# A change to a kernel

A Trainium2 kernel in raw Bass. Each change is traced through the code before it is run; then its result is given, and at the end why.

## The inputs

From the reference program:

~~~python
D_MODEL = 1024
BATCH = 1
SEQ = 1024
DEPTH = 2
CHUNK = 64
HEAD_DIM = 64
A_HEADS = 8
A_LEFT_CHUNKS = 8
A_BAND = (A_LEFT_CHUNKS + 1) * CHUNK
A_MAX_REL = 128
A_WIDTH = A_HEADS * HEAD_DIM
B_HEADS = 8
B_KV_HEADS = 2
B_WINDOW = 128
B_LEFT_CHUNKS = B_WINDOW // CHUNK - 1
B_BAND = (B_LEFT_CHUNKS + 1) * CHUNK
B_WIDTH = B_HEADS * HEAD_DIM
B_KV_WIDTH = B_KV_HEADS * HEAD_DIM
D_FF = ((8 * D_MODEL // 3 + 255) // 256) * 256
ROPE_THETA = 10000.0
EPS = 1e-6
NEG_INF = -1e30
IN_WIDTH = 3 * A_WIDTH + B_WIDTH + 2 * B_KV_WIDTH + 2 * D_MODEL
kernel_name = "hybrid_chunk_relbias_swa_sink_gated"
_drawn_inputs = setup_inputs
def setup_inputs(seed: int = 0) -> dict:
    key = jax.random.key(seed)
    ks = jax.random.split(key, 14)
    f32 = jnp.float32
    nrm = lambda k, shape, sc: jax.random.normal(k, shape, f32) * sc
    return {
        "x": nrm(ks[0], (BATCH, SEQ, D_MODEL), 1.0),
        "g_mix": 1.0 + nrm(ks[1], (DEPTH, D_MODEL), 0.02),
        "w_in": nrm(ks[2], (DEPTH, D_MODEL, IN_WIDTH), D_MODEL ** -0.5),
        "b_gate": nrm(ks[3], (DEPTH, 2 * D_MODEL), 0.01),
        "rel_table": nrm(ks[4], (DEPTH, 2 * A_MAX_REL + 1, A_HEADS), 0.5),
        "sinks": nrm(ks[5], (DEPTH, B_HEADS), 0.5),
        "w_branch_a": nrm(ks[6], (DEPTH, A_WIDTH, D_MODEL), A_WIDTH ** -0.5),
        "w_branch_b": nrm(ks[7], (DEPTH, B_WIDTH, D_MODEL), B_WIDTH ** -0.5),
        "w_out": nrm(ks[8], (DEPTH, D_MODEL, D_MODEL), D_MODEL ** -0.5),
        "g_ffn": 1.0 + nrm(ks[9], (DEPTH, D_MODEL), 0.02),
        "w_gate_up": nrm(ks[10], (DEPTH, D_MODEL, 2 * D_FF), D_MODEL ** -0.5),
        "w_down": nrm(ks[11], (DEPTH, D_FF, D_MODEL), D_FF ** -0.5),
        "g_final": 1.0 + nrm(ks[12], (D_MODEL,), 0.02),
    }
def setup_inputs(seed=0):
    import zlib
    import numpy as np
    out = dict(_drawn_inputs(seed))
    spreads = {}
    factors = {'g_mix': 8.0, 'b_gate': 8.0, 'sinks': 8.0, 'g_ffn': 2.674, 'g_final': 2.888}
    for name, (base, spread) in spreads.items():
        noise = np.random.default_rng([zlib.crc32(name.encode()), seed]).standard_normal(out[name].shape)
        drawn = base * np.exp(spread * noise) if base else spread * noise
        out[name] = __import__('jax').numpy.asarray(drawn.astype(out[name].dtype))
    for name, factor in factors.items():
        out[name] = (out[name] * factor).astype(out[name].dtype)
    return out
~~~

## The kernel

This version passes the check below. Parts that the changes do not touch are left out, as marked.

~~~python
from contextlib import ExitStack
import concourse.bass as bass
from concourse import mybir
F32 = mybir.dt.float32
F32R = mybir.dt.float32r
ALU = mybir.AluOpType
ACT = mybir.ActivationFunctionType
P = 128
SEQ = 1024
D = 1024
DEPTH = 2
KT = D // P
HALF = 512
NHALF = SEQ // HALF
CHUNK = 64
HD = 64
HEADS = 8
FIRST_PIECE = 2 * P
LAG = 4
NPROBS = 3
NSTAT = 8
GROUPS = 4
NBLK = SEQ // P
A_BLOCKS = 5
A_COLS = A_BLOCKS * P
# ... lines 26 to 28 left out
FF_TILES = D_FF // P
FF_A, FF_B = 6, 5
FF_PIECES = FF_TILES // (FF_A + FF_B)
XK = KT // 2
PAIRS = FF_TILES // 2
PRODUCTS = 7
# ... lines 35 to 41 left out
UP_ORDER = tuple((q, i) for i in UP_FIRST for q in range(2)) + tuple((q, i) for q in range(2, FF_TILES) for i in range(PRODUCTS))
# ... lines 43 to 47 left out
RING_USES = tuple(len(range(r, STEPS, RING_STEPS)) for r in range(RING_STEPS))
OUT_PARTS = ((0, 0, 4), (0, 4, 8), (1, 0, 3), (1, 3, 6), (1, 6, 8))
EPS = 1e-6
NEG = -1e30
PROJ_TILES = 2 + 4 * GROUPS
# ... lines 53 to 78 stand in the diff
    return i % 2, i // 2
def bank_of_half(hh):
    return hh % 4 if hh < HEAD_HALVES else hh % 2
def h_slot(k):
    return (k + XK) % KT
def up_place(q, i):
    return 2 * UP_FIRST.index(i) + q if q < 2 else PRODUCTS * q + i
def take_place(q, i):
    j = UP_TAKES.index(i)
# ... lines 88 to 104 left out
def build(nc, x_t, w_lin, w_gu, w_dn_a, w_dn_b, gains, gate_bias, rel, sink_in, rope_in, consts_in, out_t):
    ctx = ExitStack()
    with ctx:
        def sem(name):
            return ctx.enter_context(nc.semaphore(name))
        KB = 1024
        arena = ctx.enter_context(nc.sbuf_tensor("arena", [P, 207 * 256 + 128], F32))
        base = 16512
        def at(name, shape, dtype, offset):
            return nc.alloc_sbuf_tensor_at(name, shape, dtype, offset=base + offset)
        H, X, R = 0, 64 * KB, 96 * KB
        RING, TAB = R + 72 * KB, R + 96 * KB
        h_hi = at("h_hi", [P, KT, SEQ], F32R, H)
# ... lines 118 to 139 stand in the diff
        op_at = [KB * k for k in (0, 16, 32, 144, 128, 112, 96)]
        op_hi = [at(f"op_hi{i}", [P, XK, HALF], F32R, op_at[i]) for i in range(PRODUCTS)]
# ... lines 142 to 148 left out
        first_sum, second_sum, third_sum = (at(n, [P, HALF], F32, TAB + 2 * KB * i)
                                            for i, n in enumerate(("first_sum", "second_sum", "third_sum")))
        ff_block = [at(f"ff_block{i}", [P, HALF], F32, (TAB + 6 * KB, X, X + 2 * KB, X + 4 * KB)[i]) for i in range(4)]
# ... lines 152 to 169 left out
        rope = at("rope", [P, 2, SEQ], F32, TAB)
# ... lines 171 to 182 left out
        def bank(b):
            return ps[:, b, :]
# ... lines 185 to 190 left out
        v_ps = bank(7)
# ... lines 192 to 201 left out
        tile_used = sem("tile_used")
        proj_done = sem("proj_done")
# ... lines 204 to 210 stand in the diff
        rope_step = sem("rope_step")
        rope_ready = sem("rope_ready")
        v_staged = sem("v_staged")
        v_turned = sem("v_turned")
        v_ready = sem("v_ready")
        rel_loaded = sem("rel_loaded")
        masks_made = sem("masks_made")
        scores_done = sem("scores_done")
        scores_free = sem("scores_free")
        sink_max = sem("sink_max")
        max_ready = sem("max_ready")
        turned = sem("turned")
        turned_ready = sem("turned_ready")
        head_done = sem("head_done")
# ... lines 225 to 227 left out
        total_ready = sem("total_ready")
# ... lines 229 to 236 left out
        rstd_ready = sem("rstd_ready")
# ... lines 238 to 309 left out
        def _(sp):
            sp.dma_start(gain[:, :, :], gains).then_inc(gain_loaded, 16)
            def load(slot, src, t):
                sp.wait_ge(tile_ready, t + 1)
                kt = src.shape[1] // P
                sp.dma_start(w_raw[slot][:, 0:kt, :].rearrange("p k n -> p (k n)"), src).then_inc(tile_loaded[slot], 16)
# ... lines 316 to 334 left out
            def load_dn(L, i, pr):
                piece, half = ((0, 0), (0, 1), (1, 0), (1, 1))[i]
                whole, k = (w_dn_a, pr) if pr < FF_A else (w_dn_b, pr - FF_A)
                first = (L * FF_PIECES + piece) * KT + half * XK
                src = whole[bass.ds(first, XK)][:, :, k * P:(k + 1) * P].rearrange("m p n -> p m n")
# ... lines 340 to 346 left out
            def load_act(L, st):
                i, pr = divmod(st, PAIRS)
                wait_apart(sp, ff_kept[i], 16 * (L * PAIRS + pr + 1))
                if st < RING_STEPS:
                    sp.wait_ge(up_split, (L + 1) * UP_STEPS)
                else:
                    sp.wait_ge(step_done, L * STEPS + st - RING_STEPS + 1)
                sp.dma_start(act_raw[st % RING_STEPS][:, :], ff_dram[i, pr]).then_inc(act_loaded[st % RING_STEPS], 16)
            def load_x(L, k, half):
                if k == 0 and half == 0:
                    for kept in x_kept:
                        wait_apart(sp, kept, 32 * (L + 1))
                    for kept in x_kept_late:
                        wait_apart(sp, kept, 16 * (L + 1))
                    for kept in ff_kept:
                        wait_apart(sp, kept, 16 * PAIRS * (L + 1))
# ... lines 363 to 369 stand in the diff
                    load(n % 2, w_lin[L * LIN_TILES + LIN_TILES - KT + OUT_ORDER[n]], L * TILES + LIN_TILES - KT + n)
                load_up(L, 0)
# ... lines 372 to 418 left out
        def _(pe):
# ... lines 420 to 427 left out
            def tokens(half):
                return slice(half * HALF, (half + 1) * HALF)
# ... lines 430 to 445 left out
            def last_columns(half):
                if half == 0:
                    pe.wait_ge(last_added, 3 * XK)
                    pe.wait_ge(x_new, 8 * DEPTH + 4)
                    for b in range(XK):
                        mm = pe.matmul(bank(5)[:, b:b + 1], last_sum[:, b * P:(b + 1) * P], ones[:, :], start=True, stop=True)
                else:
                    pe.wait_ge(rstd_ready, 2 * DEPTH + 1)
                    for part in range(XK + 1):
                        if part > 0:
                            pe.wait_ge(last_squared, 3 * XK + part)
                        src = last_sum[:, HALF:SEQ] if part == 0 else last_sq[part + 1][:, :]
                        for b in range(XK):
                            mm = pe.matmul(bank(XK + b)[:, 0:1], src[:, b * P:(b + 1) * P], ones[:, :], start=part == 0, stop=part == XK)
                mm.then_inc(col_done, 1)
            def last_spread(half):
                pe.wait_ge(rstd_col_ready, 2 * DEPTH + half + 1)
                for b in range(XK):
                    mm = pe.matmul(bank(6 + half)[:, b * P:(b + 1) * P], rstd_col[:, XK * half + b:XK * half + b + 1].to_broadcast([P, P]),
                                   ident[:, :], start=True, stop=True)
                mm.then_inc(rstd_done, 1)
            def emptied(L, hh):
                kind, _, _, n = kind_of_half(hh)
                if kind in ("qa", "ka"):
                    pe.wait_ge(plain_staged, L * PLAINS + n + 1)
                elif kind in ("va", "vb"):
                    pe.wait_ge(v_staged, L * VALUES + n + 1)
                else:
                    pe.wait_ge(rope_step, 2 * (L * ROPES + n) + 1)
            def proj_step(L, hh, k):
                t, half = divmod(hh, NHALF)
                b, slot = bank_of_half(hh), t % 2
                if k == 0:
# ... lines 479 to 485 stand in the diff
                    pe.wait_ge(x_new, 8 * L + 5 + hh)
                j = TILE_ORDER[k]
                mm = three(bank(b), slot, j, h_hi[:, h_slot(j), tokens(half)], h_lo[:, h_slot(j), tokens(half)], k == 0, k == KT - 1,
                           (hh, k) == (2, KT - LAG) or half == 0 and k == 0 and hh != 2)
                if k == KT - 1:
                    mm.then_inc(proj_done, 1)
            def turn_values(L, hh):
                _, _, half, n = kind_of_half(hh)
                pe.wait_ge(v_staged, L * VALUES + n + 1)
                if n > 0:
                    pe.wait_ge(v_ready, L * VALUES + n)
                for j in range(4):
                    mm = pe.transpose(v_ps[:, j * P:(j + 1) * P], stage[:, j * P:(j + 1) * P], ident[:, :])
# ... lines 499 to 524 stand in the diff
                pe.wait_ge(softened, L * UNITS + u + 1)
                if u > 0:
# ... lines 527 to 529 left out
                nb = key_blocks(mixer, p)
                first = 0 if mixer == "A" else 2 - nb
                for j in range(nb):
                    mm = pe.transpose(t_ps[:, j * P:(j + 1) * P], probs[u % NPROBS][:, (first + j) * P:(first + j + 1) * P],
                                      ident[:, :])
                mm.then_inc(turned, 1)
# ... lines 536 to 544 stand in the diff
                    mm = pe.matmul(o_ps, probs_t[u % 2][:, j * P:(j + 1) * P], v[:, p + 1 - nb + j, e * HD:(e + 1) * HD],
                                   start=(j == 0), stop=(j == nb - 1))
                mm.then_inc(head_done, 1)
            def turn_pair(L, u):
# ... lines 549 to 553 left out
                pe.transpose(p_ps, o_tok[:, u // 2 % 2, :], ident[:, :]).then_inc(pair_turned, 1)
            def gate_step(L, i, k):
                which, half = divmod(i, 2)
                if k == 0:
                    if half == 0:
                        pe.wait_ge(tile_ready, L * TILES + PROJ_TILES + which + 3)
                    if i < 2:
                        emptied(L, PROJ_HALVES - 2 + i)
                    else:
                        pe.wait_ge(logit_ready, L * 4 * KT + i - 1)
                mm = three(bank(i % 2), which, k, h_hi[:, h_slot(k), tokens(half)], h_lo[:, h_slot(k), tokens(half)], k == 0, k == KT - 1,
                           half == 0 and k == 0)
# ... lines 566 to 572 stand in the diff
                        proj_step(L, 1, k)
                    if k == KT:
                        sum_columns(2 * L)
                    if k >= LAG:
                        proj_step(L, 2, k - LAG)
                        proj_step(L, 3, k - LAG)
                    if k == KT + 1:
                        spread_rstd(2 * L)
# ... lines 581 to 613 stand in the diff
                    for half in range(NHALF):
                        pe.wait_ge(logit_ready, L * 4 * KT + 4 * n + 2 * half + which - 3)
                        for k in range(KT):
                            mm = three(bank(2 * which + half), (slot + which) % 2, k, h_hi[:, h_slot(k), tokens(half)],
                                       h_lo[:, h_slot(k), tokens(half)], k == 0, k == KT - 1, half == 0 and k == 0)
                        mm.then_inc(gate_done, 1)
            def branches(L, n, t, slot):
                pe.wait_ge(o_ready, (L + 1) * KT)
                pe.wait_ge(tile_ready, t + 3)
                for half in range(NHALF):
                    pe.wait_ge(mix_ready, L * NHALF * KT + NHALF * n + half + 1)
                    for which in range(2):
                        for k in range(KT // 2):
                            mm = three(bank(4 + 2 * half + which), slot, 4 * which + k, o_hi[:, 4 * which + k, tokens(half)],
# ... lines 628 to 630 left out
            def project_out(L, n, s, first):
                pe.wait_ge(tile_ready, L * TILES + PROJ_TILES + 3 * KT + n + 3)
                for half in range(NHALF):
                    pe.wait_ge(x_mid, L * NHALF * KT + NHALF * n + half + 1)
                    for k in range(KT):
                        if first:
                            pe.wait_ge(m_ready, L * MIX_PARTS + k + 1 + (half if k == KT - 1 else 0))
                        mm = three(bank(2 * s + half), s, k, o_hi[:, k, tokens(half)], o_lo[:, k, tokens(half)],
# ... lines 639 to 719 left out
        def _(act):
            def tokens(half):
                return slice(half * HALF, (half + 1) * HALF)
# ... lines 723 to 729 left out
            def take_tile(n, i, total):
# ... lines 731 to 735 left out
                if i == KT - 1:
                    act.activation(h_hi[:, h_slot(k), :], x_sb[:, k, :], ACT.Copy, scale=gain_of(n, k)).then_inc(h_hi_ready, 1)
            def rms(n):
                act.wait_ge(col_done, n + 1)
                act.activation(rms_col[:, :], bank(5)[:, 0:NBLK], ACT.Sqrt, bias=eps[:, :], scale=1.0 / D).then_inc(rms_ready, 1)
            def take_rstd(n):
                act.wait_ge(rstd_done, n + 1)
                act.activation(rstd[:, :], flat[:, 6 * HALF:8 * HALF], ACT.Copy).then_inc(rstd_ready, 1)
            def load_rel(L, g):
                for e in range(2):
                    for r in range(2):
                        rows, cols = slice(r * 64, r * 64 + 64), slice(r * 64, r * 64 + 9 * CHUNK)
                        act.dma_start(rel_sb[rows, e, cols], rel[L * HEADS + 2 * g + e, rows, cols]).then_inc(rel_loaded, 16)
# ... lines 749 to 800 stand in the diff
                act.wait_ge(max_ready, L * UNITS + u + 1)
                st = stat[:, u % NSTAT, :]
                buf = probs[u % NPROBS]
                if mixer == "B":
                    act.activation(st[:, 4:5], st[:, 2:3], ACT.Exp)
                act.activation(buf[:, c0:c1], buf[:, c0:c1], ACT.Exp, bias=st[:, 1:2], accum_out=st[:, 3:4]).then_inc(softened, 1)
            def take_turned(L, u):
                mixer, _, _, p = unit(u)
                cols = key_blocks(mixer, p) * P
                act.wait_ge(turned, L * UNITS + u + 1)
                if u >= 2:
                    act.wait_ge(head_done, L * UNITS + u - 1)
                act.activation(probs_t[u % 2][:, 0:cols], t_ps[:, 0:cols], ACT.Copy).then_inc(turned_ready, 1)
            def take_pair(L, u):
                mixer, g, _, p = unit(u)
                act.wait_ge(pair_turned, L * (UNITS // 2) + u // 2 + 1)
                if u == 1:
                    act.wait_ge(x_saved, 16 * (L + 1))
# ... lines 819 to 832 stand in the diff
                        take_turned(L, s - 2)
                    if s >= 4 and s % 2 == 1:
# ... lines 835 to 853 stand in the diff
                    act.activation(o_hi[:, j, :], x_sb[:, j, :], ACT.Copy).then_inc(o_hi_ready, 1)
            def open_gates(L, n):
# ... lines 856 to 860 left out
            def collect(L, pos):
                k = OUT_ORDER[pos]
                act.wait_ge(x_mid, L * NHALF * KT + NHALF * (pos + 1) + 4)
# ... lines 864 to 872 left out
            def scale_late(L, i):
                cols = slice(0, SEQ) if i == 0 else tokens(i - 1)
# ... lines 875 to 1078 left out
        def _(dve):
            def tokens(half):
                return slice(half * HALF, (half + 1) * HALF)
# ... lines 1082 to 1100 left out
            def add_squares(total, first):
# ... lines 1102 to 1104 left out
                else:
                    dve.wait_ge(sum_ready, total + 1)
                    dve.tensor_tensor(sumsq[:, :], sumsq[:, :], squares[:, :], ALU.add).then_inc(sum_ready, 1)
# ... lines 1108 to 1110 left out
            def prepare(L):
                for e in range(2):
                    dve.memset(rel_sb[0:64, e, 9 * CHUNK:A_COLS], NEG)
                    last = dve.memset(rel_sb[64:128, e, 0:CHUNK], NEG)
                last.then_inc(masks_made, 1)
                dve.wait_ge(masks_made, L + 1)
            def take_half(L, hh):
                kind, g, half, n = kind_of_half(hh)
# ... lines 1119 to 1168 stand in the diff
                    dve.tensor_tensor(rope[:, i, :], rope[:, i, :], rstd[:, :], ALU.mult).then_inc(rope_scaled, 1)
                dve.wait_ge(rope_scaled, 2 * (L + 1))
            def row_max(L, u):
                mixer, g, e, p = unit(u)
                c0, c1 = score_columns(mixer, p)
                if mixer == "A":
                    if u % UNITS_PER_GROUP == 0:
                        dve.wait_ge(rel_loaded, (L * GROUPS + g + 1) * 64)
# ... lines 1177 to 1181 left out
                if u >= NPROBS:
                    dve.wait_ge(turned, L * UNITS + u - NPROBS + 1)
                if c0 % P:
                    dve.memset(buf[:, 0:c0], 0.0)
                wait_apart(dve, scores_done, L * UNITS + u + 1)
                dve.tensor_tensor_reduce(buf[:, c0:c1], s_ps(c1 - c0), bias, 1.0, -3e38,
                                         ALU.add, ALU.max, st[:, 0:1]).then_inc(scores_free, 1)
                dve.wait_ge(scores_free, L * UNITS + u + 2)
                if mixer == "A":
                    dve.tensor_scalar(st[:, 1:2], st[:, 0:1], -1.0, None, ALU.mult).then_inc(max_ready, 1)
# ... lines 1192 to 1198 stand in the diff
                st = stat[:, u % NSTAT, :]
                dve.wait_ge(softened, L * UNITS + u + 1)
                total = st[:, 3:4]
# ... lines 1202 to 1208 stand in the diff
                dve.wait_ge(head_done, L * UNITS + u + 1)
                dve.wait_ge(inverse_ready, L * UNITS + u + 1)
                if e == 0 and u >= 4:
                    dve.wait_ge(pair_turned, L * (UNITS // 2) + u // 2 - 1)
                dve.tensor_scalar(o_tok[:, u // 2 % 2, e * HD:(e + 1) * HD], o_ps, stat[:, u % NSTAT, 6:7], None,
                                  ALU.mult).then_inc(head_free, 1)
# ... lines 1215 to 1244 stand in the diff
                for j in range(KT):
                    dve.wait_ge(o_hi_ready, L * KT + j + 1)
                    dve.tensor_tensor(o_lo[:, j, :], x_sb[:, j, :], o_hi[:, j, :], ALU.subtract).then_inc(o_ready, 1)
            def mix_half(L, n, half, last=False):
                dve.wait_ge(branch_done, L * NHALF * KT + NHALF * n + half + 1)
                for which in range(2):
                    opened = 2 * which + half if last else 2 * half + which
                    dve.wait_ge(gate_ready, L * 4 * KT + 4 * n + opened + 1)
                    g = gated[:, which, half, :]
                    dve.tensor_tensor(g, g, bank(4 + 2 * half + which), ALU.mult).then_inc(branch_gated, 1)
                dve.wait_ge(branch_gated, 2 * (L * NHALF * KT + NHALF * n + half + 1))
# ... lines 1256 to 1610 left out
def kernel(x, g_mix, w_in, b_gate, rel_table, sinks, w_branch_a, w_branch_b, w_out, g_ffn, w_gate_up, w_down, g_final):
# ... lines 1612 to 1621 left out
    A, B = HEADS * HD, HEADS * HD
# ... lines 1623 to 1652 left out
    index = np.clip(np.arange(P)[:, None] + far - np.arange(A_COLS)[None, :], -128, 128) + 128
    rel = np.moveaxis(rel_table[:, index, :], 3, 1).reshape(DEPTH * HEADS, P, A_COLS)
    half = HD // 2
# ... lines 1656 to 1658 left out
    rope = np.stack([np.tile(cos, (4, 1)), np.concatenate([-sin, sin, -sin, sin])], axis=1).astype(np.float32)
# ... lines 1660 to 1677 left out
~~~

## The check

Each version is built for the chip and then run in the instruction-level simulator with its race detector on. The run must end, and the outputs must be finite and agree with the reference within bounds. A version can fail by a data race, a semaphore race, a deadlock, NaN or inf, wrong values, a read of memory that it has not written, or a refusal by the build. The simulator fills memory that was never written with NaN and refuses most reads of bytes that still belong to an earlier tile.

## Change 1, to the kernel above

~~~diff
--- before.py
+++ after.py
@@ -53,26 +53,46 @@
 LIN_TILES = PROJ_TILES + 3 * KT + KT
 TILES = LIN_TILES
 PROJ_HALVES = NHALF * PROJ_TILES
-HEAD_HALVES = NHALF * 6
+HEAD_HALVES = NHALF * 3
 UNITS_PER_GROUP = 4 * NBLK
 UNITS = GROUPS * UNITS_PER_GROUP
-GATE_START = UNITS - 4 * KT
+PHASE = UNITS_PER_GROUP // 2
+PHASES = 2 * GROUPS
+GATE_START = UNITS - PHASE
+PROJ = (("qa", 0), ("ka", 0), ("va", 0), ("kb", 0), ("qb", 0), ("vb", 0)) + tuple(
+    kind for g in range(1, GROUPS) for kind in (("qa", g), ("ka", g), ("va", g), ("qb", g)))
+PROJ_CLASS = {"qa": "plain", "ka": "plain", "va": "value", "vb": "value", "kb": "rope", "qb": "rope"}
 ROPES = NHALF * (1 + GROUPS)
 VALUES = NHALF * (1 + GROUPS)
 PLAINS = NHALF * 2 * GROUPS
 MIX_PARTS = KT - 1 + NHALF
+def lin_place(t):
+    kind, g = PROJ[t]
+    if g == 0:
+        return ("qa", "ka", "kb", "vb", "qb", "va").index(kind)
+    return 2 + 4 * g + ("qa", "ka", "qb", "va").index(kind)
 def kind_of_half(hh):
     t, half = divmod(hh, NHALF)
-    if t in (2, 3):
-        return ("kb", "vb")[t - 2], 0, half, half
-    g, k = divmod(t if t < 2 else t - 2, 4)
-    if k < 2:
-        return ("qa", "ka")[k], g, half, 4 * g + 2 * k + half
-    return ("qb", "va")[k - 2], g, half, NHALF * (1 + g) + half
+    kind, g = PROJ[t]
+    n = NHALF * sum(PROJ_CLASS[k] == PROJ_CLASS[kind] for k, _ in PROJ[:t]) + half
+    return kind, g, half, n
+def proj_steps(s):
+    phase, r = divmod(s, PHASE)
+    if phase >= PHASES - 1:
+        return []
+    rates = [1 if f % 2 == 0 and f > 0 else 3 for f in range(phase + 1)]
+    rate, first = rates[-1], HEAD_HALVES + sum(rates[:-1]) * PHASE // KT
+    return [(first + (rate * r + j) // KT, (rate * r + j) % KT) for j in range(rate)]
+PROJ_END = {HEAD_HALVES - 2: -2, HEAD_HALVES - 1: -1}
+PROJ_END.update({hh: s for s in range(UNITS) for hh, k in proj_steps(s) if k == KT - 1})
+def halves_at(s, *kinds):
+    return [hh for hh, end in PROJ_END.items() if end == s and kind_of_half(hh)[0] in kinds]
 def unit(u):
     g, r = divmod(u, UNITS_PER_GROUP)
-    p, k = divmod(r, 4)
-    return "AB"[k // 2], g, k % 2, p
+    return "AB"[r // PHASE], g, r % 2, r % PHASE // 2
+def number_b(u):
+    g, r = divmod(u, UNITS_PER_GROUP)
+    return g * PHASE + r - PHASE + 1
 def gate_order(n, i):
     if isinstance(n, int) and n == KT - 1:
         return divmod(i, 2)
@@ -118,22 +138,22 @@
         h_lo = at("h_lo", [P, KT, SEQ], F32R, H + 32 * KB)
         x_sb = at("x_sb", [P, KT, SEQ], F32, X)
         x_dram = nc.dram_tensor("x_saved", (P, KT, SEQ), F32, kind="Internal").ap()
-        qa_hi = [at(f"qa_hi{i}", [P, SEQ], F32R, R + 64 * KB * (1 - i)) for i in range(2)]
-        qa_lo = [at(f"qa_lo{i}", [P, SEQ], F32R, R + 64 * KB * (1 - i) + 4 * KB) for i in range(2)]
-        ka = [[at(f"ka{i}{e}", [P, SEQ], F32R, (X + 4 * KB * (GROUPS - 1 + GROUPS * e), R + 44 * KB + 512 + 4 * KB * e)[i])
-               for e in range(2)] for i in range(2)]
-        qa_twice = [at(f"qa_twice{i}", [P, P], F32R, R + 62 * KB + 768 + 512 * i) for i in range(2)]
-        qb = [at(f"qb{i}", [P, SEQ], F32, R + 8 * KB + 4 * KB * i) for i in range(2)]
-        kb = at("kb", [P, SEQ], F32, R + 16 * KB)
-        va = [at(f"va{i}", [P, NBLK, P], F32, R + 20 * KB + 4 * KB * i) for i in range(2)]
-        vb = at("vb", [P, NBLK, P], F32, R + 28 * KB)
+        qs = [at(f"qs{e}", [P, SEQ], F32R, (X + 4 * KB * (GROUPS - 1), R)[e]) for e in range(2)]
+        qbs = [at(f"qbs{e}", [P, SEQ], F32R, (X + 4 * KB * (2 * GROUPS - 1), R + 4 * KB)[e]) for e in range(2)]
+        kb_hi = [at(f"kb_hi{e}", [P, SEQ], F32R, R + 8 * KB + 4 * KB * e) for e in range(2)]
+        kb_lo = [at(f"kb_lo{e}", [P, SEQ], F32R, R + 16 * KB + 4 * KB * e) for e in range(2)]
+        vb = at("vb", [P, NBLK, P], F32, R + 24 * KB)
+        va = at("va", [P, NBLK, P], F32, R + 28 * KB)
         rel_sb = at("rel_sb", [P, 2, A_COLS], F32, R + 32 * KB)
         probs = [at(f"probs{i}", [P, A_COLS], F32, R + 37 * KB + 2560 * i) for i in range(NPROBS)]
+        ka_lo = [at(f"ka_lo{e}", [P, SEQ], F32R, R + 44 * KB + 512 + 4 * KB * e) for e in range(2)]
         probs_t = [at(f"probs_t{i}", [P, A_COLS], F32, R + 52 * KB + 512 + 2560 * i) for i in range(2)]
         stage = at("stage", [P, HALF], F32, R + 57 * KB + 512)
         swapped = at("swapped", [P, HALF], F32, R + 59 * KB + 512)
-        o_tok = at("o_tok", [P, 2, P], F32, R + 61 * KB + 512)
-        stat = at("stat", [P, NSTAT, 8], F32, R + 62 * KB + 512)
+        turning = at("turning", [P, HALF], F32, R + 61 * KB + 512)
+        stat = at("stat", [P, NSTAT, 8], F32, R + 63 * KB + 512)
+        ka_hi = [at(f"ka_hi{e}", [P, SEQ], F32R, R + 64 * KB + 4 * KB * e) for e in range(2)]
+        o_tok = at("o_tok", [P, 2, P], F32, TAB + 14592)
         o_hi = at("o_hi", [P, KT, SEQ], F32R, R)
         o_lo = at("o_lo", [P, KT, SEQ], F32R, R + 32 * KB)
         gated = at("gated", [P, 2, NHALF, HALF], F32, R + 64 * KB)
@@ -204,7 +224,10 @@
         plain_staged = sem("plain_staged")
         plain_hi_ready = sem("plain_hi_ready")
         plain_ready = sem("plain_ready")
-        twice_ready = sem("twice_ready")
+        ka_doubled = sem("ka_doubled")
+        kb_doubled = sem("kb_doubled")
+        rope_sum = sem("rope_sum")
+        rope_hi_ready = sem("rope_hi_ready")
         rope_swapped = sem("rope_swapped")
         rope_loaded = sem("rope_loaded")
         rope_scaled = sem("rope_scaled")
@@ -363,7 +386,9 @@
                 cols = slice(half * HALF, (half + 1) * HALF)
                 sp.dma_start(x_sb[:, k, cols], x_dram[:, k, cols]).then_inc(x_again, 16)
             for L in range(DEPTH):
-                with sp.Fori(0, (LIN_TILES - KT) // 2) as i:
+                for t in range(PROJ_TILES):
+                    load(t % 2, w_lin[L * LIN_TILES + lin_place(t)], L * TILES + t)
+                with sp.Fori(PROJ_TILES // 2, (LIN_TILES - KT) // 2) as i:
                     for s in range(2):
                         load(s, w_lin[L * LIN_TILES + 2 * i + s], L * TILES + 2 * i + s)
                 for n in range(KT):
@@ -479,7 +504,7 @@
                     if half == 0:
                         pe.wait_ge(tile_ready, L * TILES + t + 3)
                     if hh >= 4:
-                        emptied(L, hh - (4 if hh < HEAD_HALVES + 2 else 2))
+                        emptied(L, hh - (4 if hh < HEAD_HALVES else 2))
                 if hh == 0:
                     pe.wait_ge(h_ready, L * KT + k + 1)
                 if hh < 4 and k == 0:
@@ -499,26 +524,24 @@
                 mm.then_inc(v_turned, 1)
             def scores(L, u):
                 mixer, g, e, p = unit(u)
-                if u % UNITS_PER_GROUP == 0:
-                    pe.wait_ge(plain_ready, L * PLAINS + 4 * (g + 1))
-                if u % UNITS_PER_GROUP == 2:
-                    pe.wait_ge(rope_ready, L * ROPES + NHALF * (g + 2))
+                if mixer == "A":
+                    if u % PHASE in (0, PHASE // 2):
+                        pe.wait_ge(ka_doubled, L * NHALF * GROUPS + NHALF * g + p // 4 + 1)
+                    q, k_hi, k_lo = qs[e], ka_hi[e], ka_lo[e]
+                else:
+                    if u % PHASE in (0, PHASE // 2):
+                        pe.wait_ge(kb_doubled, NHALF * (L + 1))
+                        pe.wait_ge(rope_ready, L * ROPES + NHALF * (g + 1) + p // 4 + 1)
+                    q, k_hi, k_lo = qbs[e], kb_hi[e], kb_lo[e]
                 pe.wait_ge(scores_free, L * UNITS + u + 1)
-                rows = slice(e * HD, (e + 1) * HD)
                 c0, c1 = score_columns(mixer, p)
                 cols = c1 - c0
                 k0 = (p + 1) * P - cols
                 out = s_ps(cols)
                 queries = slice(p * P, (p + 1) * P)
-                if mixer == "A":
-                    pe.wait_ge(twice_ready, L * (UNITS // 2) + 2 * (u // 4) + u % 4 + 1)
-                    k = ka[g % 2][e]
-                    pieces = ((0, cols),) if cols <= HALF else ((0, FIRST_PIECE), (FIRST_PIECE, cols))
-                    for c, d in pieces:
-                        pe.matmul(out[:, c:d], qa_twice[u % 2][:, :], k[:, k0 + c:k0 + d], start=True, stop=False)
-                        mm = pe.matmul(out[:, c:d], qa_lo[g % 2][rows, queries], k[rows, k0 + c:k0 + d], start=False, stop=True)
-                else:
-                    mm = pe.matmul(out, qb[g % 2][rows, queries], kb[rows, k0:k0 + cols], start=True, stop=True)
+                for c, d in ((0, cols),) if cols <= HALF else ((0, FIRST_PIECE), (FIRST_PIECE, cols)):
+                    pe.matmul(out[:, c:d], q[:, queries], k_hi[:, k0 + c:k0 + d], start=True, stop=False)
+                    mm = pe.matmul(out[:, c:d], q[:, queries], k_lo[:, k0 + c:k0 + d], start=False, stop=True)
                 mm.then_inc(scores_done, 1)
             def turn(L, u):
                 mixer, g, e, p = unit(u)
@@ -536,9 +559,10 @@
             def weigh(L, u):
                 mixer, g, e, p = unit(u)
                 nb = key_blocks(mixer, p)
-                v = va[g % 2] if mixer == "A" else vb
-                if u % UNITS_PER_GROUP == 0:
-                    pe.wait_ge(v_ready, L * VALUES + NHALF * (g + 2))
+                v = va if mixer == "A" else vb
+                if u % PHASE in (0, PHASE // 2):
+                    t = PROJ.index(("va", g) if mixer == "A" else ("vb", 0))
+                    pe.wait_ge(v_ready, L * VALUES + kind_of_half(NHALF * t + p // 4)[3] + 1)
                 pe.wait_ge(turned_ready, L * UNITS + u + 1)
                 pe.wait_ge(head_free, L * UNITS + u + 1)
                 for j in range(nb):
@@ -566,7 +590,6 @@
                 if k == KT - 1:
                     mm.then_inc(gate_done, 1)
             def attention(L):
-                values = [hh for hh in range(PROJ_HALVES) if kind_of_half(hh)[0] in ("vb", "va")]
                 for k in range(KT + LAG):
                     if k < KT:
                         proj_step(L, 0, k)
@@ -581,33 +604,28 @@
                 for hh in range(4, HEAD_HALVES):
                     for k in range(KT):
                         proj_step(L, hh, k)
-                    if hh - 2 in values:
-                        turn_values(L, hh - 2)
-                turn_values(L, HEAD_HALVES - 2)
+                emptied(L, 2)
+                emptied(L, 3)
                 for s in range(UNITS + 4):
-                    g, r = divmod(s, UNITS_PER_GROUP)
-                    ahead = g < GROUPS - 1
-                    hh = HEAD_HALVES + 8 * g + r // 4
-                    if 0 < s < UNITS:
+                    if s < UNITS:
                         scores(L, s)
-                    if ahead:
-                        proj_step(L, hh, 2 * (r % 4))
-                    if s == 0:
-                        emptied(L, HEAD_HALVES - 2)
-                        emptied(L, HEAD_HALVES - 1)
-                        scores(L, s)
+                    steps = proj_steps(s)
+                    for hh, k in steps[:1]:
+                        proj_step(L, hh, k)
                     if s >= 4 and s % 2 == 1 and s - 4 < UNITS:
                         turn_pair(L, s - 4)
-                    if GATE_START <= s < GATE_START + 4 * KT:
-                        gate_step(L, *divmod(s - GATE_START, KT))
+                    if GATE_START <= s < UNITS:
+                        gate_step(L, *divmod(2 * (s - GATE_START), KT))
                     if 2 <= s < UNITS + 2:
                         turn(L, s - 2)
                     if 3 <= s < UNITS + 3:
                         weigh(L, s - 3)
-                    if ahead:
-                        proj_step(L, hh, 2 * (r % 4) + 1)
-                    if s % 4 == 1 and HEAD_HALVES + s // 4 - 1 in values:
-                        turn_values(L, HEAD_HALVES + s // 4 - 1)
+                    for hh, k in steps[1:]:
+                        proj_step(L, hh, k)
+                    if GATE_START <= s < UNITS:
+                        gate_step(L, *divmod(2 * (s - GATE_START) + 1, KT))
+                    for hh in halves_at(s - 2, "va", "vb"):
+                        turn_values(L, hh)
             def gates(L, n, t, slot):
                 for which in range(2):
                     pe.wait_ge(tile_ready, t + which + 3)
@@ -749,52 +767,64 @@
             def raise_half(L, hh):
                 kind, g, half, n = kind_of_half(hh)
                 cols = slice(half * HALF, (half + 1) * HALF)
-                if kind in ("qa", "ka"):
-                    act.wait_ge(plain_staged, L * PLAINS + n + 1)
-                    if g >= 2 and half == 0:
-                        act.wait_ge(head_done, L * UNITS + (g - 1) * UNITS_PER_GROUP)
-                if kind == "qa":
-                    act.activation(qa_hi[g % 2][:, cols], stage[:, :], ACT.Copy).then_inc(plain_hi_ready, 1)
-                if kind == "ka":
+                act.wait_ge(plain_staged, L * PLAINS + n + 1)
+                if kind == "qa" and half == 0:
                     if g == 0:
                         act.wait_ge(x_saved, 16 * (L + 1))
-                    for e in range(2):
-                        rows = slice(e * HD, (e + 1) * HD)
-                        op = act.activation(ka[g % 2][e][rows, cols], stage[rows, :], ACT.Copy)
-                    op.then_inc(plain_hi_ready, 1)
-            def double_queries(L, u):
-                mixer, g, e, p = unit(u)
-                if mixer == "A":
-                    act.wait_ge(plain_ready, L * PLAINS + 4 * g + p // 4 + 1)
-                    if u >= 4:
-                        act.wait_ge(scores_done, L * UNITS + u - 3)
-                    for r in range(2):
-                        op = act.activation(qa_twice[u % 2][r * HD:(r + 1) * HD, :],
-                                            qa_hi[g % 2][e * HD:(e + 1) * HD, p * P:(p + 1) * P], ACT.Copy)
-                    op.then_inc(twice_ready, 1)
-            def swap_half(L, hh, quads=range(4)):
+                    else:
+                        act.wait_ge(scores_done, L * UNITS + (g - 1) * UNITS_PER_GROUP + PHASE)
+                for e in range(2):
+                    rows, others = slice(e * HD, (e + 1) * HD), slice((1 - e) * HD, (2 - e) * HD)
+                    if kind == "qa":
+                        op = act.activation(qs[e][rows, cols], stage[rows, :], ACT.Copy)
+                    else:
+                        act.activation(ka_hi[e][rows, cols], stage[rows, :], ACT.Copy)
+                        op = act.activation(ka_hi[e][others, cols], stage[rows, :], ACT.Copy)
+                op.then_inc(plain_hi_ready, 1)
+            def double_keys(L, hh):
                 kind, g, half, n = kind_of_half(hh)
-                if kind in ("kb", "qb"):
-                    act.wait_ge(proj_done, L * PROJ_HALVES + hh + 1)
-                    if n > 0:
-                        act.wait_ge(rope_ready, L * ROPES + n)
+                cols = slice(half * HALF, (half + 1) * HALF)
+                if kind == "ka":
+                    act.wait_ge(plain_ready, L * PLAINS + n + 1)
+                else:
+                    act.wait_ge(rope_ready, L * ROPES + n + 1)
+                for e in range(2):
+                    rows, others = slice(e * HD, (e + 1) * HD), slice((1 - e) * HD, (2 - e) * HD)
+                    k = (ka_lo if kind == "ka" else kb_lo)[e]
+                    op = act.activation(k[others, cols], k[rows, cols], ACT.Copy)
+                op.then_inc(ka_doubled if kind == "ka" else kb_doubled, 1)
+            def raise_turned(L, hh):
+                kind, g, half, n = kind_of_half(hh)
+                cols = slice(half * HALF, (half + 1) * HALF)
+                act.wait_ge(rope_sum, L * ROPES + n + 1)
+                if kind == "qb" and g > 0 and half == 0:
+                    act.wait_ge(scores_done, L * UNITS + g * UNITS_PER_GROUP)
+                for e in range(2):
+                    rows, others = slice(e * HD, (e + 1) * HD), slice((1 - e) * HD, (2 - e) * HD)
+                    if kind == "qb":
+                        op = act.activation(qbs[e][rows, cols], turning[rows, :], ACT.Copy)
                     else:
-                        act.wait_ge(rstd_ready, 2 * L + 1)
-                    src = bank(bank_of_half(hh))
-                    for quad in quads:
-                        other = quad ^ 1
-                        op = act.activation(swapped[32 * quad:32 * quad + 32, :], src[32 * other:32 * other + 32, :], ACT.Copy)
-                    if quads[-1] == 3:
-                        op.then_inc(rope_swapped, 1)
+                        act.activation(kb_hi[e][rows, cols], turning[rows, :], ACT.Copy)
+                        op = act.activation(kb_hi[e][others, cols], turning[rows, :], ACT.Copy)
+                op.then_inc(rope_hi_ready, 1)
+            def swap_half(L, hh):
+                kind, g, half, n = kind_of_half(hh)
+                act.wait_ge(proj_done, L * PROJ_HALVES + hh + 1)
+                if n > 0:
+                    act.wait_ge(rope_sum, L * ROPES + n)
+                src = bank(bank_of_half(hh))
+                for quad in range(4):
+                    other = quad ^ 1
+                    op = act.activation(swapped[32 * quad:32 * quad + 32, :], src[32 * other:32 * other + 32, :], ACT.Copy)
+                op.then_inc(rope_swapped, 1)
             def take_values(L, hh):
                 kind, g, half, n = kind_of_half(hh)
-                if kind in ("va", "vb"):
-                    act.wait_ge(v_turned, L * VALUES + n + 1)
-                    if g >= 2 and half == 0:
-                        act.wait_ge(head_done, L * UNITS + (g - 1) * UNITS_PER_GROUP)
-                    v = vb if kind == "vb" else va[g % 2]
-                    act.activation(v[:, 4 * half:4 * half + 4, :], v_ps.rearrange("p (b d) -> p b d", d=P),
-                                   ACT.Copy).then_inc(v_ready, 1)
+                act.wait_ge(v_turned, L * VALUES + n + 1)
+                if kind == "va" and g > 0 and half == 0:
+                    act.wait_ge(head_done, L * UNITS + (g - 1) * UNITS_PER_GROUP + PHASE)
+                v = vb if kind == "vb" else va
+                act.activation(v[:, 4 * half:4 * half + 4, :], v_ps.rearrange("p (b d) -> p b d", d=P),
+                               ACT.Copy).then_inc(v_ready, 1)
             def soften(L, u):
                 mixer, g, e, p = unit(u)
                 c0, c1 = score_columns(mixer, p)
@@ -819,14 +849,11 @@
                 tile = g + (GROUPS if mixer == "B" else 0)
                 act.activation(x_sb[:, tile, p * P:(p + 1) * P], p_ps, ACT.Copy).then_inc(pair_ready, 1)
             def attention(L):
-                for hh in range(HEAD_HALVES):
+                for hh in range(4):
                     raise_half(L, hh)
-                    swap_half(L, hh)
-                    if hh >= 2:
-                        take_values(L, hh - 2)
-                take_values(L, HEAD_HALVES - 2)
-                for u in range(2):
-                    double_queries(L, u)
+                    if hh > 2:
+                        double_keys(L, hh - 1)
+                double_keys(L, 3)
                 for s in range(UNITS + 4):
                     g, r = divmod(s, UNITS_PER_GROUP)
                     if 2 <= s < UNITS + 2:
@@ -835,19 +862,21 @@
                         take_pair(L, s - 4)
                     if s < UNITS:
                         soften(L, s)
-                    if r == UNITS_PER_GROUP - 2 and g < GROUPS - 1:
-                        act.wait_ge(scores_free, L * UNITS + s + 1)
+                    if r == PHASE + 1 and g < GROUPS - 1:
+                        act.wait_ge(scores_free, L * UNITS + s)
                         load_rel(L, g + 1)
-                    hh = HEAD_HALVES + s // 4 - 1
-                    if s + 2 < UNITS:
-                        double_queries(L, s + 2)
-                    if s >= 4 and s % 4 == 1 and hh < PROJ_HALVES:
+                    for hh in halves_at(s - 1, "qa", "ka"):
                         raise_half(L, hh)
-                        swap_half(L, hh, (0, 1))
-                    if s >= 4 and s % 4 == 2 and hh < PROJ_HALVES:
-                        swap_half(L, hh, (2, 3))
-                    if s % 4 == 2 and hh < PROJ_HALVES:
+                    for hh in halves_at(s - 2, "ka"):
+                        double_keys(L, hh)
+                    for hh in halves_at(s - 3, "va", "vb"):
                         take_values(L, hh)
+                    for hh in halves_at(s - 1, "kb", "qb"):
+                        swap_half(L, hh)
+                    for hh in halves_at(s - 2, "kb", "qb"):
+                        raise_turned(L, hh)
+                    for hh in halves_at(s - 3, "kb"):
+                        double_keys(L, hh)
             def split_o(L):
                 act.wait_ge(pair_ready, (L + 1) * (UNITS // 2))
                 for j in range(KT):
@@ -1119,50 +1148,48 @@
                 src, r = bank(bank_of_half(hh)), rstd[:, tokens(half)]
                 if hh == 0:
                     dve.wait_ge(rstd_ready, 2 * L + 1)
-                if g >= 2 and half == 0 and kind == "qb":
-                    dve.wait_ge(head_done, L * UNITS + (g - 1) * UNITS_PER_GROUP)
-                if kind in ("kb", "qb"):
+                if PROJ_CLASS[kind] == "rope":
                     dve.wait_ge(rope_swapped, L * ROPES + n + 1)
-                else:
-                    dve.wait_ge(proj_done, L * PROJ_HALVES + hh + 1)
-                if kind in ("qa", "ka", "va", "vb"):
-                    plains = n if kind in ("qa", "ka") else 4 * (g + 1)
-                    values = n if kind in ("va", "vb") else NHALF * (1 + g) if g else 0
-                    if plains:
-                        dve.wait_ge(plain_ready, L * PLAINS + plains)
-                    if values:
-                        dve.wait_ge(v_turned, L * VALUES + values)
-                    scale = HD ** -0.5 if kind == "qa" else 1.0
-                    dve.scalar_tensor_tensor(stage[:, :], src, scale, r, ALU.mult, ALU.mult) \
-                       .then_inc(v_staged if kind in ("va", "vb") else plain_staged, 1)
-                else:
-                    dve.scalar_tensor_tensor((kb if kind == "kb" else qb[g % 2])[:, tokens(half)], src,
-                                             1.0 if kind == "kb" else HD ** -0.5, rope[:, 0, tokens(half)],
+                    if n > 0:
+                        dve.wait_ge(rope_ready, L * ROPES + n)
+                    dve.scalar_tensor_tensor(turning[:, :], src, 1.0 if kind == "kb" else HD ** -0.5, rope[:, 0, tokens(half)],
                                              ALU.mult, ALU.mult).then_inc(rope_step, 1)
+                    return
+                dve.wait_ge(proj_done, L * PROJ_HALVES + hh + 1)
+                staged = [kind_of_half(h) for h in range(hh) if PROJ_CLASS[kind_of_half(h)[0]] != "rope"]
+                if staged:
+                    last, _, _, m = staged[-1]
+                    if PROJ_CLASS[last] == "plain":
+                        dve.wait_ge(plain_ready, L * PLAINS + m + 1)
+                    else:
+                        dve.wait_ge(v_turned, L * VALUES + m + 1)
+                dve.scalar_tensor_tensor(stage[:, :], src, HD ** -0.5 if kind == "qa" else 1.0, r, ALU.mult, ALU.mult) \
+                   .then_inc(v_staged if PROJ_CLASS[kind] == "value" else plain_staged, 1)
             def lower_half(L, hh):
                 kind, g, half, n = kind_of_half(hh)
-                if kind in ("qa", "ka"):
+                turned = PROJ_CLASS[kind] == "rope"
+                if turned:
+                    dve.wait_ge(rope_hi_ready, L * ROPES + n + 1)
+                else:
                     dve.wait_ge(plain_hi_ready, L * PLAINS + n + 1)
-                if kind == "qa":
-                    dve.tensor_tensor(qa_lo[g % 2][:, tokens(half)], stage[:, :], qa_hi[g % 2][:, tokens(half)],
-                                      ALU.subtract).then_inc(plain_ready, 1)
-                if kind == "ka":
-                    for e in range(2):
-                        rows, others = slice(e * HD, (e + 1) * HD), slice((1 - e) * HD, (2 - e) * HD)
-                        k = ka[g % 2][e]
-                        op = dve.tensor_tensor(k[others, tokens(half)], stage[rows, :], k[rows, tokens(half)], ALU.subtract)
-                    op.then_inc(plain_ready, 1)
+                src = turning if turned else stage
+                for e in range(2):
+                    rows, others = slice(e * HD, (e + 1) * HD), slice((1 - e) * HD, (2 - e) * HD)
+                    if kind in ("qa", "qb"):
+                        q = (qbs if turned else qs)[e]
+                        op = dve.tensor_tensor(q[others, tokens(half)], src[rows, :], q[rows, tokens(half)], ALU.subtract)
+                    else:
+                        hi, lo = ((kb_hi, kb_lo) if turned else (ka_hi, ka_lo))
+                        op = dve.tensor_tensor(lo[e][rows, tokens(half)], src[rows, :], hi[e][rows, tokens(half)], ALU.subtract)
+                op.then_inc(rope_ready if turned else plain_ready, 1)
             def turn_half(L, hh):
                 kind, g, half, n = kind_of_half(hh)
-                if kind in ("kb", "qb"):
-                    dve.scalar_tensor_tensor(swapped[:, :], swapped[:, :], 1.0 if kind == "kb" else HD ** -0.5,
-                                             rope[:, 1, tokens(half)], ALU.mult, ALU.mult).then_inc(rope_step, 1)
+                dve.scalar_tensor_tensor(swapped[:, :], swapped[:, :], 1.0 if kind == "kb" else HD ** -0.5,
+                                         rope[:, 1, tokens(half)], ALU.mult, ALU.mult).then_inc(rope_step, 1)
             def add_half(L, hh):
                 kind, g, half, n = kind_of_half(hh)
-                if kind in ("kb", "qb"):
-                    dst = (kb if kind == "kb" else qb[g % 2])[:, tokens(half)]
-                    dve.wait_ge(rope_step, 2 * (L * ROPES + n + 1))
-                    dve.tensor_tensor(dst, dst, swapped[:, :], ALU.add).then_inc(rope_ready, 1)
+                dve.wait_ge(rope_step, 2 * (L * ROPES + n + 1))
+                dve.tensor_tensor(turning[:, :], turning[:, :], swapped[:, :], ALU.add).then_inc(rope_sum, 1)
             def scale_rope(L):
                 dve.wait_ge(rope_loaded, 16 * (L + 1))
                 for i in range(2):
@@ -1192,7 +1219,7 @@
                 else:
                     sink = sinks[:, bass.ds(L * HEADS + g + GROUPS * e, 1)]
                     dve.tensor_scalar(st[:, 1:2], st[:, 0:1], sink, -1.0, ALU.max, ALU.mult).then_inc(sink_max, 1)
-                    dve.wait_ge(sink_max, L * (UNITS // 2) + 2 * (u // 4) + u % 4 - 1)
+                    dve.wait_ge(sink_max, L * (UNITS // 2) + number_b(u))
                     dve.tensor_tensor(st[:, 2:3], sink, st[:, 1:2], ALU.add).then_inc(max_ready, 1)
             def invert(L, u):
                 mixer, g, e, p = unit(u)
@@ -1202,7 +1229,7 @@
                 if mixer == "B":
                     total = st[:, 5:6]
                     dve.tensor_tensor(total, st[:, 3:4], st[:, 4:5], ALU.add).then_inc(total_ready, 1)
-                    dve.wait_ge(total_ready, L * (UNITS // 2) + 2 * (u // 4) + u % 4 - 1)
+                    dve.wait_ge(total_ready, L * (UNITS // 2) + number_b(u))
                 dve.reciprocal(st[:, 6:7], total).then_inc(inverse_ready, 1)
             def take_head(L, u):
                 mixer, g, e, p = unit(u)
@@ -1215,30 +1242,32 @@
             def scale_logit(L, n, b, which, half):
                 dve.tensor_tensor(gated[:, which, half, :], bank(b), rstd[:, tokens(half)], ALU.mult).then_inc(logit_ready, 1)
             def attention(L):
-                for hh in range(HEAD_HALVES):
-                    if hh == 4:
-                        scale_rope(L)
+                for hh in range(HEAD_HALVES - 1):
                     take_half(L, hh)
-                    lower_half(L, hh)
-                    turn_half(L, hh)
-                    add_half(L, hh)
+                    if hh < 4:
+                        lower_half(L, hh)
                 for s in range(UNITS + 5):
-                    hh = HEAD_HALVES + s // 4 - 1
-                    if s >= 4 and hh < PROJ_HALVES:
-                        if s % 4 == (3 if kind_of_half(hh)[0] == "qb" else 0):
-                            take_half(L, hh)
-                        if s % 4 == 3:
-                            lower_half(L, hh)
-                    if s >= 8 and s % 4 < 2 and hh <= PROJ_HALVES:
-                        (turn_half, add_half)[s % 4](L, hh - 1)
+                    for hh in halves_at(s - 1, "qa", "ka", "va", "vb"):
+                        take_half(L, hh)
                     if s < UNITS:
                         row_max(L, s)
+                    if s == 1:
+                        scale_rope(L)
                     if 1 <= s <= UNITS:
                         invert(L, s - 1)
                     if 3 <= s < UNITS + 3:
                         take_head(L, s - 3)
-                    i, r = divmod(s - GATE_START - KT, KT)
-                    if i >= 0 and r == 0:
+                    for hh in halves_at(s - 2, "qa", "ka"):
+                        lower_half(L, hh)
+                    for hh in halves_at(s - 3, "kb", "qb"):
+                        lower_half(L, hh)
+                    for hh in halves_at(s - 2, "kb", "qb"):
+                        take_half(L, hh)
+                        turn_half(L, hh)
+                        add_half(L, hh)
+                    i, r = divmod(s - GATE_START, PHASE // 4)
+                    if 0 < i <= 4 and r == 0:
+                        i -= 1
                         dve.wait_ge(gate_done, L * 4 * KT + i + 1)
                         scale_logit(L, 0, i % 2, *divmod(i, 2))
             def split_o(L):
~~~

### Trace

1. The hunks, in order.
- Constants: `HEAD_HALVES` 12→6, `PHASE`=32, `PHASES`=8, `GATE_START`=224, the `PROJ` order, `kind_of_half`, `proj_steps`, `PROJ_END`, `unit`, `number_b`.
- Buffers: `qs`, `qbs`, `kb_hi/lo`, `ka_hi/lo`, single `va`, `turning`; `stat` and `o_tok` move.
- Semaphores: `ka_doubled`, `kb_doubled`, `rope_sum`, `rope_hi_ready` replace `twice_ready`.
- SP: static loads through `lin_place`.
- PE: `emptied` offset, `scores`, `weigh`, `attention`.
- ACT: `raise_half`, `double_keys`, `raise_turned`, `swap_half`, `take_values`, and the loop.
- DVE: `take_half`, `lower_half`, `turn_half`, `add_half`, `number_b`, and the loop.

2. Does the projection schedule fit? Rates by phase 0..6 are 3,3,1,3,1,3,1. Each phase gives 32·rate/8 halves: 12,12,4,12,4,12,4 = 60, while `PROJ_HALVES` = 2·18 = 36 and `HEAD_HALVES` = 6. But `f % 2 == 0 and f > 0` over 60+6 = 66 halves would overrun. Recheck the tile count: `PROJ` has 6 + 3·4 = 18 tiles, so 36 halves and 30 remain.

3. Correction of step 2: 32 steps at rate 1 are 32 k-steps, which is 4 halves; at rate 3, 96 k-steps, 12 halves. The comprehension reads `1 if f % 2 == 0 and f > 0 else 3`, so phases 0,1,3,5 have rate 3 and 2,4,6 have rate 1: 4·12 + 3·4 = 60. The first half past phase 0 is 6 + 3·32//8 = 18. Phase 1 covers halves 18..29, phase 2 30..33, and phase 3 starts at 34. Half 36 is reached at phase 3, r = 5 or so.
- Is anything bounding it? `PROJ_END.update(... for hh, k in proj_steps(s) if k == KT - 1)` takes each hh, and `halves_at` filters with `kind_of_half(hh)[0]`.
- `kind_of_half(36)` does `t = 18; PROJ[18]`, an index past an 18-tuple: IndexError when `halves_at` first meets it.

4. Is the generator evaluated as assumed? `halves_at(s, ...)` tests `end == s` before `kind_of_half(hh)`, so the exception arises only when s reaches the end of half 36. In phase 3, s = 96 + r, steps are (34 + (3r+j)//8, ...). Half 36 has indices 16..23 and ends at 3r+j = 23, r = 7, s = 103. On PE, earlier, `proj_step(L, 36, 0)` at r = 5 (index 16) does `t = 18`, waits for `tile_ready`, and for `hh >= 4` calls `emptied(L, 34)`; at half 38 it calls `emptied(L, 36)`, which hits `PROJ[18]`. Either way the Python trace would raise, if the arithmetic holds. An error this plain calls for checking the constants.

5. Check of `PHASE`. `UNITS_PER_GROUP = 4 * NBLK`, `NBLK = SEQ // P` = 8, giving 32, not 64. So `PHASE` = 16, `UNITS` = 4·32 = 128 and `GATE_START` = 112. Steps 1 to 4 used the wrong size. Redone: phases give 6,6,2,6,2,6,2 = 30 halves, and 6 + 30 = 36 exactly. First halves: 6, 12, 18, 20, 26, 28, 34. Every `sum(rates[:-1]) * 16 // 8` is exact. Step 3's suspicion is withdrawn.

6. Are the halves ready for their phases? Head halves 0..5 are qa0, ka0, va0. Phase 0 (A of group 0): halves 6..11 = kb0, qb0, vb0. Phase 1 (B0): 12..17 = qa1, ka1, va1. Phase 2 (A1): 18,19 = qb1. Phase 3: 20..25 = group 2's qa, ka, va. Phase 4: qb2 (26,27). Phase 5: 28..33. Phase 6: 34,35 = qb3. Each is needed one phase later, so the order is sound.
- `lin_place`: kb,0→2, qb,0→4, vb,0→3, va,0→5; for g=1: 6..9 as qa, ka, qb, va. The old `kind_of_half` order was qa, ka, kb, vb, then qb0, va0, then qa1 at t=6, which matches.

7. First half ends. Rate 3: half 6 has indices 0..7, ending at r=2; half 7 index 15, r=5; half 8 index 23, r=7; half 9 index 31, r=10; half 10 index 39, r=13; half 11 index 47, r=15. Head: half 4 → -2, half 5 → -1.
- va0 on DVE: `range(HEAD_HALVES - 1)` takes halves 0..4; half 5 is taken at s=0 by `halves_at(-1)`. PE: `turn_values(4)` at s=0, `turn_values(5)` at s=1. ACT `take_values`: half 4 at s=1, half 5 at s=2.
- `weigh` for u=0 runs at s=3 and waits `v_ready` for half 4, n=0. Half 5 is waited at p=4 through `u % PHASE == 8`.

8. Does the head deadlock? PE's half 4 waits `emptied(L, 0)`, half 5 `emptied(L, 1)`: `plain_staged`, set by DVE. DVE: take 0, lower 0 needs `plain_hi_ready` from ACT `raise_half(0)`, which waits only `plain_staged` and `x_saved`. ACT: raise 0,1,2,3, `double_keys(2)` when hh=3, then `double_keys(3)`. `raise_half(3)` needs DVE take 3, after lower 2, satisfied. DVE take 4 waits `proj_done` 5. PE then `emptied` 2 and 3. No cycle.
- DVE take 5 at s=0 waits `v_turned` ≥ 1, from PE's `turn_values(4)` at s=0 of PE. PE at s=0 first runs `scores(0)`, needing `scores_free` ≥ L·UNITS+1. In the passing code DVE adds one per `row_max` and waits `+u+2`, so a seed of 1 exists; u=0 closes. It then needs `ka_doubled` ≥ 1, from ACT's head. PE's proj step half 6 k=0: `emptied(L, 4)` by offset 2, since 6 is not `< HEAD_HALVES`. Half 4 is staged by DVE before its loop. PE then reaches `turn(…)` only at s=2, and `turn_values(4)` runs. Closed.
- PE s=1: `scores(1)` needs `scores_free` 2, from DVE `row_max(0)` after take 5. Fine. `turn_values(5)` waits `v_staged` 2 (done) and `v_ready` ≥ 1 from ACT `take_values(4)` at ACT s=1, after `soften(0)` and `soften(1)`. `soften(1)` needs `max_ready` 2, from DVE `row_max(1)`, which needs `scores(1)`, already issued. Closed.

9. Banks: `bank_of_half(hh)` is hh%4 below 6, else hh%2. Half 4→0, 5→1, 6→0, 7→1. Halves 2,3 on banks 2,3 feed score and other banks, guarded by `emptied(L, 2)` and `emptied(L, 3)`. Half 6 reuses bank 0 after half 4; it is emptied. `sum_columns` uses bank 5 and `spread_rstd` banks 6 and 7, read by `take_rstd`. `v_ps` is bank 7, and `turn_values(4)` follows `v_staged`, which follows `rstd_ready` at DVE's hh==0. Closed.

10. Rope chain: half 6 ends at PE s=2. ACT `swap_half(6)` at s=3, DVE `take_half(6)` at s=4, `turn_half`, `add_half`; ACT `raise_turned(6)` at s=4; DVE `lower_half(6)` at s=5; ACT `double_keys` at s=5. ACT s=4's `raise_turned` waits `rope_sum`, set at the end of DVE s=4. All issued earlier. Closed.
- PE half 8 k=0: index 16, r=5, waits `emptied(L, 6)`: `rope_step` ≥ 2n+1 with n=0, from DVE s=4. At PE s=5, `scores(5)` already needs DVE's `row_max(4)`. Closed. Both reads of bank 0 are done: the ACT swap precedes DVE's take through `rope_swapped`.
- Half 7 ends s=5: swap at 6 waits `rope_sum` ≥ 1, DVE take 7 at s=7 waits `rope_ready` ≥ 1 from s=5. Does the wait protect `swapped` and `turning`? `rope_sum` covers reads of `swapped`; `rope_ready` follows `rope_hi_ready`, and DVE reads `turning` last. Is ACT's `double_keys` reading `turning`? No, it reads `kb_lo`.
- Half 8 (qb0) ends at 7: swap at s=8, take at s=9, lower at s=10. Half 9 at 10. Order holds; n is 2 for qb0, and `ROPES`=10 counts 2+8.

11. Plain staging order on DVE: half 10 (vb0) taken at s=14 and half 11 at s=16. The previous staged of half 10 is half 5 (value, m=1): `v_turned` ≥ 2. For half 12 (ends index 7, r=2, s=18), taken s=19, the previous is vb half 11: m=3, `v_turned` 4, from PE s=17. At DVE s=19, PE needs nothing past `scores(18)`. Half 13 ends at s=21, taken s=22; it waits `plain_ready` for 12, lowered at s=20. Half 17 ends 31, taken s=32. Closed. With half 5 at s=0 and vb staged later, `stage` has a single owner at a time.

12. Reuse guards. `raise_half(12)` at ACT s=19 writes `qs` and waits `scores_done` ≥ 0+16: all A0 scores. `qs` low rows written by `lower_half` follow through `plain_hi_ready`. `ka_hi` of half 14 is written later on ACT, after the same wait; `ka_lo` on DVE at half 14's lower follows `plain_hi_ready`. Half 14 ends s=23. Does the ka guard cover every read? It rests on the qa wait on the same queue, and all A0 matmuls are in that count. `ka_lo` was also read by ACT's `double_keys(3)`; `scores` waited on that. Closed.
- `qbs`: qb1 (18,19) at rate 1: half 18 ends index 7, s=39, `raise_turned` at s=41 waits `scores_done` ≥ 32. Good. `va`: half 16 ends s=16+10=... index 39, r=13, s=29; `take_values` at s=32 waits `head_done` ≥ 16. A0's last head is issued at PE s=18. Closed.
- `rel_sb`: `load_rel` at r=17 waits `scores_free` ≥ s = 17. `row_max(15)` sets `scores_free` 17 under the seed of one. All A reads are done. Group 1 needs it at s=32.
- `x_sb` overlap: `qs[0]` at X+12K is tile 3, `qbs[0]` at X+28K is tile 7. Pair tiles: mixer A writes tile g, B writes 4+g. Tile 3 is written by A of group 3, while `qs[0]` still serves A3.

13. Is that a race? `take_pair(L, u)` for group 3 A writes `x_sb[:, 3, p*P:(p+1)*P]` while `qs[0]` spans the same [P, 1024] columns. Pair p is written after units e=0,1 of block p; `qs[0][:, queries]` for block p is read only by unit (p, e=0), already scored. Later blocks read other columns. `pair_turned` follows the scores through the chain `scores_done`→`max_ready`→`softened`→`turned`→`head_done`→`head_free`→`pair_turned`. The old code put `ka[0]` of group 2 at tiles 3 and 7, but here the column match closes it. The same holds for `qbs[0]` and tile 7 in B3, provided no later write to qs occurs: qa3's writes end in phase 5.
- First write to `qs[0]` overwrites x: `x_saved` is waited in `raise_half` at qa g=0. `qbs[0]` on ACT comes later on that queue; the DVE writes follow ACT's. PE and DVE do not read x there. h tiles are made before. Closed.

14. Space. R is 96K; `stat` R+63.5K takes 256 bytes, `turning` R+61.5K..63.5K, `ka_hi` R+64K..72K ends at RING. `ka_lo` R+44.5K..52.5K meets `probs_t` at 52.5K; `probs` 37K+7.5K = 44.5K. `probs_t` ends 57.5K, `stage` 59.5K, `swapped` 61.5K. `rel_sb` 32K+5K = 37K. `o_tok` at TAB+14592, 1024 bytes, ends TAB+15616; `rope` takes TAB..TAB+8K. Arena: 207·1024+512 bytes = 212480; TAB = 192K, so end is 196608+15616 = 212224, within it. What else sits at TAB+8K..15.25K (rstd, 4K) is in left-out lines; the bytes cannot be checked.
- `gated` at R+64K overlays `ka_hi`. `scale_logit` writes `gated` from DVE s = 112+4 = 116, phase 7 (B3), after all A scores (done by s=111). The DVE's `scores_done` waits of later units cover it. The old code had `qa_hi` there.
- `gated` is 8K: ends R+72K. The gate timing: PE gate half i uses s=112+4i..+3 with two k per step, ends s=115+4i; DVE waits at s=116+4i. The last i=3 at s=128, within UNITS+5. PE gate i=2 at s=120 k=0 waits `logit_ready` ≥ i-1 = 1, from DVE s=116. Fine. Gate i<2 waits `emptied(34)`, `emptied(35)`: rope n=8,9, done. Half 35 ends s=111, swapped at 112, taken at 113; PE gate 1 starts at s=116. Closed.

15. Gate 0 uses bank 0 (half 34) and tile slot: `which % 2`. `tile_ready` counts with `PROJ_TILES + which + 3`. The SP loads 18 static then `Fori(9, 21)`, i.e. tiles 18..41; `LIN_TILES` = 18+24+8 = 50, (50-8)//2 = 21. Same total. Who marks tiles free or splits them is in left-out lines (`tile_used`, `three(... )`'s flag). The flag `(hh, k) == (2, KT - LAG) or half == 0 and k == 0 and hh != 2` is unchanged, and tiles are consumed in the same count.
- Does the splitter (an engine not printed) depend on ACT or DVE? `tile_ready` work in the left-out part is unseen; the GpSimd queue is possible.

16. Legality of operands. `dve.tensor_tensor(q[others], src[rows], q[rows], subtract)`: both inputs start in the same quadrant, the output elsewhere, which is allowed. ACT copies cross partitions 0↔64; the prior code did the same form with `qa_twice`, and the chip note on dim 0 holds. Matmuls are full K=128: q rows for e=0 are hi in 0..63 and lo in 64..127; `k_hi` hi,hi and `k_lo` lo,lo. Sum = (qh+ql)(kh+kl). For e=1, `qs[1]` hi is in rows 64..127, lo in 0..63; K duplicated. Right. F32R operands are written by ACT and DVE as F32R. The first piece has `start=True` in its own columns: A with cols 640 splits at 256; the second `start` piece in 256..640. `s_ps` lines are left out, but the split is the old one.

17. Same-engine hazards. `lower_half` reads `hi` written by ACT after `plain_hi_ready`. `double_keys` reads `lo` after `plain_ready`. `add_half` waits `rope_step` 2(n+1). The ACT-to-ACT write of `kb_hi` has no later same-engine reader. `take_half(hh=6)` reads `rope`: `scale_rope` at s=1 ends with a wait on itself. For the rope load, the `rope` load's guard in layer 1 is in left-out lines. `turn_half` writes `swapped` after `rope_swapped`. Is `rope_step` on two writes ambiguous for `emptied`'s `2n+1`? Both increments come from DVE in order, the first being `take_half`.
- `emptied` for va halves, n at `v_staged`: the n of the new `kind_of_half` counts class order: va0 0,1; vb0 2,3; va1 4,5; PE's `turn_values` uses the same. For plains: qa0, ka0, qa1... 4g+2k+half, unchanged.

18. `double_keys` for ka half in B phase: halves 14, 15 end s=23, 26 (indices 23, 31: r=7, 10). At ACT s=25, it waits `plain_ready` for n from DVE `lower_half` at s=25, after `row_max(25)` and `take_head(22)`. ACT reached s=25 after `soften(25)`, so DVE gets there; `take_head(22)` needs PE s=25 `weigh(22)`, needing ACT's `take_turned(22)` at s=24. Closed. ACT `raise_half` at s=24 waits DVE take at s=24, first in that step; it waits `plain_ready` of 13, lowered at s=23. Closed.
- `raise_half` at s=19: waits `scores_done` 16, issued. `take_values(16)` at s=32 needs `v_turned`, PE s=31. PE half 18's bank reuse waits `emptied(16)`, taken DVE s=30. Closed. PE half 17 starts index 40, s=29, `emptied(15)`: taken at DVE s=27. `scores(29)` already needs DVE `row_max(28)`. Closed.
- Half 11 taken DVE s=16 while PE half 13 starts at index 8, s=18: closed. Half 10 start index 32, s=10, needs `emptied(8)`: DVE take at s=9 after `row_max(9)`, which needs `scores(9)`, issued. DVE s=9 take waits `rope_swapped` from ACT s=8. Closed. Half 9 start index 24, s=8, needs 7 from DVE s=7. Closed.

19. Counting semaphores with `number_b`: u=16 gives 1; u=31, 16; u=48, 17. For the last, 127: 48+31-16+1 = 64 = UNITS/2. Order of increments matches. `take_pair`: u odd, e=1, p correct; `o_tok` slot u//2%2; `tile` by mixer. `wait x_saved` at u==1 stays.
- `row_max`'s `u % UNITS_PER_GROUP == 0` wait stays first in the A phase. Its left-out `bias` lines may use B's mask; unseen.

20. Weighing. Every traced wait chain closes, the overlays close by column or by completed scores, and the schedule fills exactly 36 halves. The riskiest new access is `qs[0]` and `qbs[0]` lying on `x_sb` tiles 3 and 7 while `take_pair` writes those tiles; it closes by the per-block columns and `pair_turned`. What remains is `o_tok`'s place beside unseen buffers near TAB+14592, and layer 1 overlays in left-out lines. The forecast is a pass.

Verdict before the run: it passes the check (chance of passing: 77 in 100).

### Result

The version passed the check. It also gave the right result on a Trainium2 chip.

## Why change 1 passed

A near version deadlocked:

~~~text
DeadlockException: Deadlock detected!
simulate(): machine quiescent with 27 timeline(s) still parked — deadlock:
  core 0 I-16392: parked on SemWait { wait: SyncWait { sync_type: semaphore, id: 146, ant_name: Some("turned"), wait_mode: sem_ge_imm, wait_value: Some(21), wait_reg: None }, receive_overhead_ns: 4 }
  core 0 I-1639: parked on SemWait { wait: SyncWait { sync_type: semaphore, id: 123, ant_name: Some("tile_used"), wait_mode: sem_ge_reg, wait_value: None, wait_reg: Some("Pool_tmp_1636") }, receive_overhead_ns: 8 }
[cut]
~~~

From that version to this one:

~~~diff
--- before.py
+++ after.py
@@ -81,6 +81,6 @@
     if phase >= PHASES - 1:
         return []
-    rate = 1 if phase % 2 == 0 and phase > 0 else 3
-    first = HEAD_HALVES + (6 * ((phase + 1) // 2) + 2 * (max(phase - 1, 0) // 2) if phase else 0)
+    rates = [1 if f % 2 == 0 and f > 0 else 3 for f in range(phase + 1)]
+    rate, first = rates[-1], HEAD_HALVES + sum(rates[:-1]) * PHASE // KT
     return [(first + (rate * r + j) // KT, (rate * r + j) % KT) for j in range(rate)]
 PROJ_END = {HEAD_HALVES - 2: -2, HEAD_HALVES - 1: -1}
~~~

The schedule is where this version could most easily break. With `PHASE` = 16, the line `rate, first = rates[-1], HEAD_HALVES + sum(rates[:-1]) * PHASE // KT` gives first halves 6, 12, 18, 20, 26, 28, 34. Every half from 6 to 35 is projected once, before its use.

The near version's closed form gives 6, 12, 12, 20, 20, 28, 28. Halves 12 and 13 are projected twice and 18 and 19 never. `PROJ_END.update` keeps the later end, so half 12's end moves from s=18 to s=39, and DVE would stage it only at s=40. On PE at s=21, half 14 begins in `steps[1:]`, after `turn(L, 19)`. It calls `emptied(L, 12)`, which needs `plain_staged` 5 in layer 0, while only four plain halves are staged. `turned` therefore stops at 20. ACT's `take_turned(L, 20)` at s=22 waits for 21, the printed value. That this instruction is the parked one is likely, since the message names no engine for it. The `tile_used` wait likely follows from the stopped PE.

The rule comes from the code: each half must end exactly once, in the order that the counting waits assume.

The trace in hindsight. The forecast was right. Steps 5 to 7 decided it: first halves 6, 12, 18, 20, 26, 28, 34 and 36 halves filled. Step 1's "`PHASE`=32" and "`GATE_START`=224" are false: 16 and 112. Step 2's "12,12,4,12,4,12,4 = 60" is false: 6,6,2,6,2,6,2 = 30. Step 3's "IndexError" is false: the last half is 35. Its ranges, phase 1 at 18..29, phase 2 at 30..33 and phase 3 from 34, are false too: 12..17, 18..19 and from 20. Step 4's "phase 3, s = 96 + r" is false: s = 48 + r. Step 5 withdrew these. Steps 14, 15, 17 and 19 left `rstd`'s place, `tile_used`, the rope load and `bias` to left-out lines. The result settles those doubts for the check, and the correct chip result agrees.

To carry over. When a change makes a schedule formula-driven with alternating rates, compute the first index of every phase and check that the indices tile the range once, then follow the earliest counting wait that a repeated or skipped index would starve.
